# A change to a kernel

A Trainium2 kernel in raw Bass. Each change is traced through the code before it is run; then its result is given, and at the end why.

## The inputs

From the reference program:

~~~python
D_MODEL = 1024
BATCH = 1
SEQ = 256
DEPTH = 2
N_MIXERS = 2
N_RWKV_LAYERS = (DEPTH + N_MIXERS - 1) // N_MIXERS
N_DIFF_LAYERS = DEPTH // N_MIXERS
NORM_EPS = 1e-6
RW_HEAD = 64
RW_HEADS = D_MODEL // RW_HEAD
RW_WIDTH = RW_HEADS * RW_HEAD
RW_N_PROJ = 4
RW_N_MIX = 6
DECAY_LORA = max(32, int(round(1.8 * D_MODEL ** 0.5 / 32)) * 32)
ICLR_LORA = max(32, int(round(1.8 * D_MODEL ** 0.5 / 32)) * 32)
GN_EPS = 64e-5
DA_HEADS = 8
DA_QK_DIM = D_MODEL // DA_HEADS // 2
DA_V_DIM = 2 * DA_QK_DIM
DA_WIDTH = DA_HEADS * DA_V_DIM
DA_SUBLN_EPS = 1e-5
ROPE_THETA = 10000.0
Q_BLOCK = 128
PLE_DIM = 256
N_A_LAYERS = DEPTH // 2
N_B_LAYERS = DEPTH - N_A_LAYERS
D_FF = 2816
FFN_HALF = 0.5
SSM_EXPAND = 2
SSM_D_INNER = SSM_EXPAND * D_MODEL
SSM_HEAD_DIM = 64
SSM_HEADS = SSM_D_INNER // SSM_HEAD_DIM
SSM_GROUPS = 4
SSM_STATE = 128
SSM_CONV = 4
SSM_CHUNK = 256
SSM_CONV_DIM = SSM_D_INNER + 2 * SSM_GROUPS * SSM_STATE
SSM_IN_DIM = SSM_D_INNER + SSM_CONV_DIM + SSM_HEADS
def setup_inputs(seed=0):
    out = dict(first_inputs(seed))
    for name, value in second_inputs(seed + 1).items():
        if name != "x":
            out[name + "_2"] = value
    return out
def setup_inputs(seed=0):
    import zlib
    import numpy as np
    out = dict(_drawn_inputs(seed))
    spreads = {}
    factors = {'rw_w1': 8.0,
     'rw_w2': 8.0,
     'rw_k_k': 2.859,
     'rw_ln_b': 4.516,
     'da_lq1': 5.737,
     'da_lk1': 8.0,
     'da_lq2': 4.596,
     'da_lk2': 7.792,
     'pe_norm': 3.29,
     'ssm_conv_b_2': 5.06,
     'kv_norm_2': 5.269,
     'k_norm_2': 8.0,
     'attn_norm_2': 8.0,
     'q_norm_2': 8.0,
     'sinks_2': 36.324}
    for name, (base, spread) in spreads.items():
        noise = np.random.default_rng([zlib.crc32(name.encode()), seed]).standard_normal(out[name].shape)
        drawn = base * np.exp(spread * noise) if base else spread * noise
        out[name] = __import__('jax').numpy.asarray(drawn.astype(out[name].dtype))
    for name, factor in factors.items():
        out[name] = (out[name] * factor).astype(out[name].dtype)
    return out
~~~

## The kernel

This version passes the check below. Parts that the changes do not touch are left out, as marked.

~~~python
from contextlib import ExitStack
import math
import numpy as np
import concourse.bass as bass
from concourse import mybir
F32 = mybir.dt.float32
F32R = mybir.dt.float32r
ALU = mybir.AluOpType
ACT = mybir.ActivationFunctionType
X = mybir.AxisListType.X
P = 128
T = 256
TT = T // P
D = 1024
# ... lines 15 to 17 left out
COLS = 512
SLAB_K = 4
BANKS = 8
RAW_SLOTS, PART_SLOTS = 3, 3
# ... lines 22 to 25 left out
SSM_H = 32
CONV_ORDER = (4, 5, 0, 1, 2, 3)
# ... lines 28 to 87 left out
    def step(self, ins):
        ins.then_inc(self.sem, 1)
        self.n += 1
        self.last = (self.sem, self.n)
    def settle(self):
        if self.last:
            self.eng.wait_ge(*self.last)
# ... lines 95 to 275 left out
def program(nc, A, out):
# ... lines 277 to 297 left out
    with ExitStack() as ctx:
# ... lines 299 to 304 left out
        xn = sb("xn", [P, TT, D])
# ... lines 306 to 311 left out
        junk = sb("junk", [P, COLS], mybir.dt.bfloat16)
# ... lines 313 to 318 left out
        minus_half = sb("minus_half", [P, 32])
# ... lines 320 to 360 left out
        bias = sb("bias", [P, 16, T], scope=ff)
# ... lines 362 to 367 left out
        sq_tok = sb("sq_tok", [P, TT, D], scope=sw)
        sq_ch = sb("sq_ch", [P, KD, T], scope=sw)
        s_sc = sb("s_sc", [P, 2, 2, T], scope=sw)
        s_pr = sb("s_pr", [P, 2, TT, 2, T], scope=sw)
        s_at = sb("s_at", [P, 2, 3, P], scope=sw)
        s_sm = sb("s_sm", [P, 16, 8], scope=sw)
        sinks = sb("sinks", [P, 16], scope=sw)
        q_norm = sb("q_norm", [P, 64], scope=sw)
# ... lines 376 to 379 left out
        sw_stat = sb("sw_stat", [P, 2, 32], scope=sw)
# ... lines 381 to 407 left out
        gate = sb("gate", [P, TT, D], scope=da)
        rot = sb("rot", [P, TT, D], scope=da)
        q_ch = sb("q_ch", [P, KD, T], scope=da)
        k_ch = sb("k_ch", [P, KD, T], scope=da)
        expo = sb("expo", [P, 2, 2, T], scope=da)
        att = sb("att", [P, 2, TT, T], scope=da)
        att_ch = sb("att_ch", [P, 2, 3, P], scope=da)
        sm = sb("sm", [P, 8 * TT, 8], scope=da)
        lq = sb("lq", [P, 4, 64], scope=da)
        lam = sb("lam", [P, 6], scope=da)
        subln = sb("subln", [P, P], scope=da)
        da_stat = sb("da_stat", [P, 2, 16], scope=da)
# ... lines 420 to 428 left out
        ld_da, ld_ssm, ld_kv, ld_swa = sem("ld_da"), sem("ld_ssm"), sem("ld_kv"), sem("ld_swa")
# ... lines 430 to 440 left out
        def event(*name):
            key = "_".join(map(str, name))
            if key not in named:
                named[key] = sem(key)
            return named[key]
        def ready(eng, *name):
            eng.wait_ge(psum_ready, jobs[name] + 1)
        def consumed(eng, *name):
            j = jobs[name]
            eng.wait_ge(bank_free[j % BANKS], j // BANKS + 1)
        def B(*name):
            return bank[jobs[name] % BANKS]
# ... lines 453 to 463 left out
        def over(x, n):
            return x.unsqueeze(1).broadcast_to([P, n, x.shape[1]])
# ... lines 466 to 491 left out
        def _(sp):
# ... lines 493 to 511 left out
            def load_extras(s):
# ... lines 513 to 523 left out
                if s == "swa":
                    h_done(sp, stage_before.get(s))
                    sp.dma_start(sinks[:, :], A["sinks_2"][0].partition_broadcast(P)).then_inc(ld_swa, 16)
                    sp.dma_start(q_norm[:, :], A["q_norm_2"][0].partition_broadcast(P)).then_inc(ld_swa, 16)
                if s == "da":
# ... lines 529 to 531 left out
                    sp.dma_start(subln[:, :], A["da_subln"][0].partition_broadcast(P)).then_inc(ld_da, 16)
# ... lines 533 to 557 left out
        def _(pool):
            O = Order(pool, pool_step)
            def power(s, what, dst, src, n):
                pool.wait_ge(event(s, what + "_mean"), 1)
                pool.tensor_tensor(dst, src, minus_half[:, 0:n], ALU.pow).then_inc(event(s, what + "_rstd"), 1)
# ... lines 563 to 568 stand in the diff
                                   minus_half[:, 0:2], ALU.pow).then_inc(event(s, "group_rstd"), 1)
            O.step(pool.memset(minus_half[:, :], -0.5))
            O.settle()
            for s in STAGES:
                power(s, "norm", stat[:, 6:8], stat[:, 4:6], 2)
                if s == "rw":
                    power(s, "kap", hstat[:, 1, :, :].rearrange("p t h -> p (t h)"),
                          hstat[:, 0, :, :].rearrange("p t h -> p (t h)"), 32)
                    for w in range(TT):
                        for gg in range(2):
                            for l in range(7):
                                for g in (2 * gg, 2 * gg + 1):
# ... lines 581 to 589 left out
                                    pool.tensor_tensor(level_a[:, g % 2, :, :], ab[:, g % 2, :, 0, :],
                                                       over(C("levels")[:, l * P:(l + 1) * P], 4), ALU.mult) \
                                        .then_inc(event(s, "level_a"), 1)
                                if w == 1 and l == 3:
                                    for t, b in (((0, 0), (0, 1)), ((1, 0),))[gg]:
# ... lines 595 to 601 stand in the diff
                            consumed(pool, s, "xt", i, j)
                        c = slice(i * COLS, (i + 1) * COLS)
                        h8 = slice(8 * i, 8 * i + 8)
                        if i == 0:
                            pool.wait_ge(event(s, "dta"), TT)
                        pool.tensor_tensor(y_tok[:, :, c].rearrange("p t (h c) -> p t h c", c=64),
                                           xs_tok[:, :, c].rearrange("p t (h c) -> p t h c", c=64),
                                           dts[:, 5, :, h8].unsqueeze(3).broadcast_to([P, TT, 8, 64]),
                                           ALU.mult).then_inc(event(s, "x_dt"), 1)
                        pool.wait_ge(event(s, "x_dt"), i + 1)
                        for t in range(TT):
                            x8 = xs_tok[:, t, c].rearrange("p (h c) -> p h c", c=64)
                            pool.tensor_tensor(x8, x8, per_head_in[:, 2, h8].unsqueeze(2).broadcast_to([P, 8, 64]),
                                               ALU.mult).then_inc(event(s, "x_d"), 1)
                    for v in range(SSM_H // 2):
                        pool.wait_ge(event(s, "y_sum"), v + 1)
                        c = slice(v * P, (v + 1) * P)
# ... lines 619 to 623 left out
                if s == "kv":
                    power(s, "head", sw_stat[:, 1, 0:4], sw_stat[:, 0, 0:4], 4)
                    consumed(pool, s, "bias")
                    pool.dma_start(bias_dram, bias_rows[:, :]).then_inc(ld_bias, 16)
                    pool.wait_ge(ld_bias, 16)
# ... lines 629 to 635 stand in the diff
            split = [0]
            def hi_parts(name, count=99):
                while split[0] < min(gemms[name][1], gemms[name][0] + count):
                    n = split[0]
                    _, _, kn, _, cols, _ = slabs[n]
                    act.wait_ge(slab_loaded[n % RAW_SLOTS], 16 * (n // RAW_SLOTS + 1))
                    if n >= PART_SLOTS:
                        slab_released(act, n - PART_SLOTS)
                    act.activation(w_hi[:, n % PART_SLOTS, 0:kn, 0:cols], raw[:, n % RAW_SLOTS, 0:kn, 0:cols],
                                   ACT.Copy).then_inc(slab_hi, 1)
                    split[0] += 1
            def squares(s):
                h_done(act, stage_before.get(s))
                for b in range(2):
                    for t in range(TT):
                        O.step(act.activation(junk[:, :], h[:, t, b * COLS:(b + 1) * COLS], ACT.Square,
                                              accum_out=stat[:, 2 * b + t:2 * b + t + 1]))
# ... lines 653 to 656 left out
            def rstd(s, t):
                if s not in DEFERRED:
                    return 1.0
                if s not in waited_for:
                    act.wait_ge(event(s, "norm_rstd"), 1)
                    waited_for.add(s)
# ... lines 663 to 681 left out
            def rwkv(s):
# ... lines 683 to 694 left out
                def take(x, b):
                    dst = {"r": rw_r, "k": rw_k, "v": rw_v, "g": rw_gate}[x]
# ... lines 697 to 789 left out
            for s in STAGES:
# ... lines 791 to 808 left out
                elif s == "da":
# ... lines 810 to 812 left out
                    dst = [q_tok, q_tok, k_tok, k_tok, v_tok, v_tok, gate, gate]
                    for i in range(8):
                        if i < 7:
                            hi_parts((s, i + 1))
                        if i == 4:
                            act.wait_ge(event(s, "lq_dots"), 1)
                            act.activation(lam[:, 2:4], lam[:, 0:2], ACT.Exp).then_inc(event(s, "lq_exp"), 1)
                        evacuate((s, i), lambda t: dst[i][:, t, (i % 2) * COLS:(i % 2 + 1) * COLS],
# ... lines 821 to 825 left out
                                             ACT.Copy), s, "qk", i)
                    def weigh_values(hd):
                        ready(act, s, "at", hd)
                        frees(act.activation(att_ch[:, hd % 2, :, :],
# ... lines 830 to 835 stand in the diff
                    for hd in range(8):
                        for qt in range(TT):
                            u, n = hd * TT + qt, (qt + 1) * P
                            act.wait_ge(event(s, "max"), u + 1)
                            if u >= 2:
                                act.wait_ge(event(s, "att"), u - 1)
                            for c in range(2):
                                frees(act.activation(expo[:, u % 2, c, 0:n], B(s, "s", hd, qt, c)[:, 0:n], ACT.Exp,
                                                     bias=sm[:, u, 2 + c:3 + c], scale=64 ** -0.5,
# ... lines 845 to 850 stand in the diff
                        if b == 0:
                            activations(s, "dao")
                elif s == "ssm":
                    hi_parts((s, "dt"))
# ... lines 855 to 858 left out
                    hi_parts((s, "z", 0))
# ... lines 860 to 862 left out
                    act.activation(dts[:, 3], dts[:, 2], ACT.Ln, bias=1.0).then_inc(event(s, "dt_log"), 1)
                    for i in range(4):
                        hi_parts((s, "z", i + 1) if i < 3 else (s, "xb", CONV_ORDER[0]))
                        evacuate((s, "z", i), lambda t: z_tok[:, t, i * COLS:(i + 1) * COLS], ACT.Silu)
                    def group_squares(g):
                        act.wait_ge(event(s, "y_gated"), 4 * g + 4)
                        for t in range(TT):
                            act.activation(junk[:, :], y_tok[:, t, g * COLS:(g + 1) * COLS], ACT.Square,
                                           accum_out=ss_stat[:, 0, 2 * g + t:2 * g + t + 1]) \
                                .then_inc(event(s, "group_squares"), 1)
                            act.wait_ge(event(s, "group_squares"), 2 * g + t + 1)
                    def conv_out(i, j):
# ... lines 875 to 877 left out
                        for c in range(2):
                            tile_ = 4 * i + 2 * j + c
                            dst = bc[:, tile_ - 16, :] if i >= 4 else conv_sum[:, n % 2, c, :]
                            act.activation(dst, conv_sum[:, n % 2, c, :], ACT.Silu,
                                           bias=conv_b[:, tile_:tile_ + 1]).then_inc(event(s, "conv_out"), 1)
# ... lines 883 to 907 left out
                    for u in range(SSM_H // 2):
# ... lines 909 to 911 left out
                        for lo2, n2, t in ((0, T, 0), (T, P, 1)):
                            ins = act.activation(seg_slot[u % 3][:, 1, lo2:lo2 + n2],
                                                 B(s, "seg", u, 1)[:, t * P:t * P + n2], ACT.Relu,
                                                 bias=dts[:, 4, t, 2 * u + 1:2 * u + 2], scale=-1.0)
# ... lines 916 to 943 left out
                elif s == "swa":
# ... lines 945 to 956 left out
                    def window_values(pr):
                        for par in range(2):
                            ready(act, s, "at", pr, par)
                            frees(act.activation(s_at[:, par, :, :],
                                                 B(s, "at", pr, par)[:, 0:3 * P].rearrange("p (i q) -> p i q", i=3),
                                                 ACT.Copy), s, "at", pr, par)
                        ready(act, s, "o", pr)
                        frees(act.activation(xn[:, :, pr * P:(pr + 1) * P],
                                             B(s, "o", pr)[:, 0:T].rearrange("p (t c) -> p t c", t=TT),
                                             ACT.Copy), s, "o", pr)
                    for pr in range(8):
                        for qt in range(TT):
                            u, n = pr * TT + qt, (qt + 1) * P
                            act.wait_ge(event(s, "max"), u + 1)
                            if pr >= 2:
                                ready(act, s, "at", pr - 2, 1)
                            for c in range(2):
                                act.activation(s_pr[:, pr % 2, qt, c, 0:n], s_sc[:, u % 2, c, 0:n], ACT.Exp,
                                               bias=s_sm[:, u, 2 + c:3 + c],
                                               accum_out=s_sm[:, u, 4 + c:5 + c]).then_inc(event(s, "exp"), 1)
# ... lines 977 to 982 stand in the diff
                    hi_parts((s, "out", 1))
                elif s.startswith("ffn"):
                    hi_parts((s, "u", 0))
# ... lines 986 to 991 left out
                    for b, (_, cols) in enumerate(blocks):
                        hi_parts((s, "u", b))
                        hi_parts((s, "v", b))
# ... lines 995 to 1004 left out
        def _(dve):
            O = Order(dve, vec_step)
            split = [0]
            def lo_parts(name, count=99):
                while split[0] < min(gemms[name][1], gemms[name][0] + count):
                    n = split[0]
                    _, _, kn, _, cols, _ = slabs[n]
                    dve.wait_ge(slab_hi, n + 1)
                    hi = w_hi[:, n % PART_SLOTS, 0:kn, 0:cols]
                    dve.tensor_tensor(w_lo[:, n % PART_SLOTS, 0:kn, 0:cols], raw[:, n % RAW_SLOTS, 0:kn, 0:cols],
                                      hi.bitcast(F32), ALU.subtract).then_inc(slab_lo, 1)
                    split[0] += 1
# ... lines 1017 to 1023 left out
            def signal(ins, sem_, value):
                ins.then_inc(sem_, 1)
                O.last = (sem_, value)
            def frees_bank(ins, *name):
                frees(ins, *name)
                O.last = (bank_free[jobs[name] % BANKS], jobs[name] // BANKS + 1)
# ... lines 1030 to 1044 left out
            def rstd(s, t):
                if s not in waited_for:
                    dve.wait_ge(event(s, "norm_rstd"), 1)
                    waited_for.add(s)
# ... lines 1049 to 1077 left out
            def add_to_h(name, c0, scale=1.0):
                cols = gemms[name][2]
                for t in range(TT):
                    ready(dve, name, t)
                    dst = h[:, t, c0:c0 + cols]
                    frees_bank(dve.scalar_tensor_tensor(out=dst, in0=B(name, t)[:, 0:cols], scalar=scale, in1=dst,
                                                        op0=ALU.mult, op1=ALU.add), name, t)
            def rwkv(s):
# ... lines 1086 to 1094 left out
                def mix(dst, m, sem_, value):
                    for k in range(KD):
                        ins = dve.scalar_tensor_tensor(out=dst[:, k, :], in0=dx_ch[:, k, :], scalar=mu[:, m, k:k + 1],
# ... lines 1098 to 1100 left out
                    signal(ins, sem_, value)
# ... lines 1102 to 1129 left out
                def per_head(x):
                    return x.rearrange("p t h -> p (t h)").unsqueeze(2).broadcast_to(heads32)
# ... lines 1132 to 1248 left out
            for s in STAGES:
# ... lines 1250 to 1272 left out
                elif s == "da":
# ... lines 1274 to 1286 left out
                    O.step(dve.tensor_scalar(lam[:, 5:6], lam[:, 4:5], -1.0, -LAMBDA_INIT, ALU.mult, ALU.add))
                    for i, x in enumerate((q_tok, k_tok)):
                        for b in range(2):
                            consumed(dve, (s, 2 * i + b), TT - 1)
                        for t in range(TT):
                            xv = x[:, t, :].rearrange("p (g c) -> p g c", c=64)
                            rv = rot[:, t, :].rearrange("p (g c) -> p g c", c=64)
                            cos = C("cos")[:, t * 64:(t + 1) * 64].unsqueeze(1).broadcast_to([P, 16, 64])
                            sin = C("sin")[:, t * 64:(t + 1) * 64].unsqueeze(1).broadcast_to([P, 16, 64])
                            O.step(dve.tensor_tensor(rv[:, :, 0:32], xv[:, :, 32:64], sin[:, :, 0:32], ALU.mult))
                            O.step(dve.tensor_tensor(rv[:, :, 32:64], xv[:, :, 0:32], sin[:, :, 32:64], ALU.mult))
                            O.settle()
                            O.step(dve.tensor_tensor(xv, xv, cos, ALU.mult))
                            O.settle()
                            signal(dve.tensor_tensor(x[:, t, :], x[:, t, :], rot[:, t, :], ALU.add),
# ... lines 1302 to 1348 stand in the diff
                    for b in range(2):
                        add_to_h((s, "out", b), b * COLS)
                        gain_next(s, b)
                elif s == "ssm":
                    norm(s, xn, "scaled")
                    lo_parts((s, "dt"))
                    activations(s)
                    signal(dve.memset(conv_in[:, :, :, 0:3], 0.0), event(s, "padded"), 1)
                    raw_, nabs, ex, lg, one_, dt, dta, nacum = (dts[:, i] for i in range(8))
                    dve.wait_ge(ld_ssm, 16 * 5)
                    for t in range(TT):
                        ready(dve, (s, "dt"), t)
                        frees_bank(dve.tensor_tensor(raw_[:, t, :], B((s, "dt"), t)[:, 0:SSM_H],
                                                     per_head_in[:, 0, :], ALU.add), (s, "dt"), t)
# ... lines 1363 to 1390 left out
                    sums = B(s, "acum")[:, 0:TT * SSM_H].rearrange("p (t h) -> p t h", t=TT)
# ... lines 1392 to 1396 left out
                    for n, i in enumerate(CONV_ORDER):
                        if n < 5:
                            lo_parts((s, "xb", CONV_ORDER[n + 1]), PART_SLOTS)
                        for j in range(2):
                            consumed(dve, (s, "xb", i), j)
                            m = 2 * n + j
                            if m >= 2:
                                dve.wait_ge(event(s, "conv_out"), 2 * (m - 1))
                                prev = CONV_ORDER[n - 1]
                                if prev < 4:
                                    ready(dve, s, "xt", prev, j)
                            for k in range(4):
                                if k:
                                    O.settle()
                                for c in range(2):
                                    tile_ = 4 * i + 2 * j + c
                                    src, dst = conv_in[:, j, c, k:k + T], conv_sum[:, j, c, :]
                                    w_ = conv_w[:, tile_, k:k + 1]
                                    if k == 0:
                                        ins = dve.tensor_scalar(dst, src, w_, None, ALU.mult)
                                    else:
                                        ins = dve.scalar_tensor_tensor(out=dst, in0=src, scalar=w_, in1=dst,
                                                                       op0=ALU.mult, op1=ALU.add)
# ... lines 1420 to 1427 stand in the diff
                        frees_bank(dve.tensor_tensor(cb[:, g, T:T + P], B(s, "cb", g)[:, T:T + P],
                                                     C("tri")[:, 0:P], ALU.mult), s, "cb", g)
                    for j in range(2):
                        consumed(dve, s, "xt", 3, j)
                    def group_mean(g):
                        dve.wait_ge(event(s, "group_squares"), 2 * g + 2)
                        signal(dve.tensor_scalar(ss_stat[:, 0, 2 * g:2 * g + 2], ss_stat[:, 0, 2 * g:2 * g + 2],
                                                 1.0 / COLS, 1e-6, ALU.mult, ALU.add), event(s, "group_mean"), g + 1)
                    def group_scale(g):
# ... lines 1437 to 1439 left out
                        c = slice(g * COLS, (g + 1) * COLS)
                        half = slice(g % 2 * COLS, (g % 2 + 1) * COLS)
# ... lines 1442 to 1449 left out
                    for u in range(SSM_H // 2 + 2):
# ... lines 1451 to 1470 left out
                        if u >= 2:
# ... lines 1472 to 1475 left out
                            ins = dve.tensor_tensor(y_tok[:, :, c], B(s, "y", v)[:, 0:T].rearrange(
# ... lines 1477 to 1492 left out
                elif s == "kv":
# ... lines 1494 to 1496 left out
                    frees_bank(dve.tensor_copy(bias_rows[:, :], B(s, "bias")[0:16, 0:BIAS_N]), s, "bias")
# ... lines 1498 to 1518 left out
                    signal(dve.tensor_scalar(sw_stat[:, 0, 0:4], sw_stat[:, 0, 0:4], 1.0 / 64, 1e-6, ALU.mult,
                                             ALU.add), event(s, "head_mean"), 1)
                    dve.wait_ge(event(s, "head_rstd"), 1)
                    for t in range(TT):
                        for g in range(2):
                            O.step(dve.scalar_tensor_tensor(out=k_tmp[:, t, g, 0, :], in0=k_tmp[:, t, g, 0, :],
                                                            scalar=sw_stat[:, 1, 2 * t + g:2 * t + g + 1],
                                                            in1=k_norm[:, :], op0=ALU.mult, op1=ALU.mult))
                    O.settle()
                    signal(dve.tensor_copy(k_tmp[:, :, :, 1, :].rearrange("p t h c -> p (t h) c"),
                                           k_tmp[:, :, :, 0, :].rearrange("p t h c -> p (t h) c")),
                           event(s, "keys"), 1)
                elif s == "swa":
                    lo_parts((s, "q", 0))
# ... lines 1533 to 1583 stand in the diff
                    for b in range(2):
                        add_to_h((s, "out", b), b * COLS)
                        gain_next(s, b)
                elif s.startswith("ffn"):
# ... lines 1588 to 1621 left out
        def _(pe):
# ... lines 1623 to 1653 left out
            def gemm_by_channel(name, hi, lo_, need):
# ... lines 1655 to 1659 left out
                for j in range(2):
                    o = begin(name, j)
                    for c in range(2):
                        dst = o[:, c * T:(c + 1) * T]
# ... lines 1664 to 1671 left out
            def turn(name, src, k0, nk=2):
                o = begin(*name)
                for k in range(nk):
                    for t in range(TT):
                        c = (k0 + k) * P
                        mm = pe.transpose(o[:, (k * TT + t) * P:(k * TT + t + 1) * P], src[:, t, c:c + P], ident)
                end(mm)
            def turn_activations(s, tag=None, wait=None):
                if wait:
                    wait()
                for i in range(4):
                    if wait is None and i % 2 == 0:
                        pe.wait_ge(event(s, "scaled"), 2 * (i // 2 + 1) if s in DEFERRED else TT)
                    turn((tag or s, "turn", i), xn, 2 * i)
# ... lines 1686 to 1706 left out
            def rwkv(s):
# ... lines 1708 to 1732 left out
                for w in range(TT):
                    for gg in range(2):
# ... lines 1735 to 1806 left out
                        for g in pair:
                            consumed(pe, s, "u", w, g)
                            o = begin(s, "y", w, g)
                            for pp in range(2):
# ... lines 1811 to 1814 left out
                                for par in range(2):
                                    c = 64 * par
                                    dst = o[:, pp * P + c:pp * P + c + 64]
# ... lines 1818 to 1838 left out
            for s in STAGES:
# ... lines 1840 to 1851 left out
                elif s == "da":
# ... lines 1853 to 1859 left out
                    def weigh_values(hd):
                        pe.wait_ge(event(s, "att"), 2 * (hd + 1))
# ... lines 1862 to 1872 left out
                    for hd in range(8):
                        for qt in range(TT):
                            for c in range(2):
                                o = begin(s, "s", hd, qt, c)
                                rows_ = slice(64 * c, 64 * c + 64)
                                pe.matmul(o[:, 0:(qt + 1) * P], q_ch[rows_, hd, qt * P:(qt + 1) * P],
                                          k_ch[rows_, hd, 0:(qt + 1) * P], start=True, stop=False)
                                end(pe.matmul(o[:, qt * P:(qt + 1) * P], ident, C("causal"), start=False, stop=True))
# ... lines 1881 to 1887 stand in the diff
                    turn_activations(s)
                    gemm((s, "dt"), x_hi[0], x_lo[0], turned(s))
                    dta = dts[:, 6]
                    for i in range(4):
# ... lines 1892 to 1898 left out
                    def turn_conv(i):
                        n = CONV_ORDER.index(i)
# ... lines 1901 to 1919 left out
                    for u in range(SSM_H // 2 + 2):
# ... lines 1921 to 1927 left out
                        if u >= 2:
# ... lines 1929 to 1932 left out
                            for c in range(2):
                                x_ = slice((2 * v + c) * 64, (2 * v + c + 1) * 64)
                                w_ = seg_slot[v % 3][:, c, :]
                                pe.matmul(o[:, c * 64:c * 64 + 64], w_[:, 0:P], y_tok[:, 0, x_], start=True, stop=True)
                                dst = o[:, P + c * 64:P + c * 64 + 64]
# ... lines 1938 to 1965 left out
                                           C("flip"), start=True, stop=True)
                    end(mm)
                elif s == "swa":
# ... lines 1969 to 1976 stand in the diff
                    def window_values(pr):
                        pe.wait_ge(event(s, "att"), 4 * (pr + 1))
                        for par in range(2):
                            o = begin(s, "at", pr, par)
                            for i, (qt, kt) in enumerate(((0, 0), (1, 0), (1, 1))):
                                mm = pe.transpose(o[:, i * P:(i + 1) * P],
                                                  s_pr[:, pr % 2, qt, par, kt * P:(kt + 1) * P], ident)
                            end(mm)
                        o = begin(s, "o", pr)
                        for par in range(2):
                            consumed(pe, s, "at", pr, par)
# ... lines 1988 to 2057 left out
~~~

## The check

Each version is built for the chip and then run in the instruction-level simulator with its race detector on. The run must end, and the outputs must be finite and agree with the reference within bounds. A version can fail by a data race, a semaphore race, a deadlock, NaN or inf, wrong values, a read of memory that it has not written, or a refusal by the build. The simulator fills memory that was never written with NaN and refuses most reads of bytes that still belong to an earlier tile. The race detector takes semaphore waits and drains, with what follows from them, as order. Queue order serves between TensorE's matmuls and transposes, except in the row-tile case below; on another engine it does not order a compute instruction's write after an earlier compute instruction's read, whatever the distance. It also counts as data races, when nothing orders them, two engines on one PSUM bank and 32-partition quadrant, reads included; two matmuls from different row tiles of one tiling mode into one bank and quadrant; and two Pool instructions in which different Q7 cores both read or both write the same 16 partitions, the cores being counted from each operand's start partition. A wait on an engine's compute instruction covers its earlier compute instructions. Most reads of SBUF or PSUM bytes last written under another tensor's name are refused, padding included.

## Change 1, to the kernel above

~~~diff
--- before.py
+++ after.py
@@ -563,6 +563,10 @@
             def group_power(s, t, b):
                 h8 = slice(8 * b, 8 * b + 8)
                 power(s, "group%d%d" % (t, b), hstat[:, 1, t, h8], hstat[:, 2, t, h8], 8)
+            def half_power(s, dst, n, b):
+                pool.wait_ge(event(s, "head_mean"), b + 1)
+                pool.tensor_tensor(dst[:, 1, b * n:(b + 1) * n], dst[:, 0, b * n:(b + 1) * n],
+                                   minus_half[:, 0:n], ALU.pow).then_inc(event(s, "head_rstd"), 1)
             def ssm_group_power(s, g):
                 pool.wait_ge(event(s, "group_mean"), g + 1)
                 pool.tensor_tensor(ss_stat[:, 1, 2 * g:2 * g + 2], ss_stat[:, 0, 2 * g:2 * g + 2],
@@ -595,7 +599,15 @@
                                         group_power(s, t, b)
                     group_power(s, 1, 1)
                 if s == "da":
-                    power(s, "head", da_stat[:, 1, :], da_stat[:, 0, :], 16)
+                    for hd in range(8):
+                        consumed(pool, s, "o", hd)
+                        if hd == 0:
+                            pool.wait_ge(event(s, "gate_gained"), 1)
+                        c = slice(hd * P, (hd + 1) * P)
+                        pool.tensor_tensor(xn[:, :, c], xn[:, :, c], gate[:, :, c], ALU.mult) \
+                            .then_inc(event(s, "head_gated"), 1)
+                        if hd in (5, 7):
+                            half_power(s, da_stat, 8, hd // 7)
                 if s == "ssm":
                     for i in range(4):
                         for j in range(2):
@@ -629,7 +641,8 @@
                     pool.dma_start(bias[:, :, :], bass.AP(bias_dram.tensor, 0, [[1, P], [BIAS_N, 16], [1, T]])) \
                         .then_inc(ld_bias, 16)
                 if s == "swa":
-                    power(s, "head", sw_stat[:, 1, :], sw_stat[:, 0, :], 32)
+                    for b in range(2):
+                        half_power(s, sw_stat, 16, b)
         @block.scalar
         def _(act):
             O = Order(act, act_step)
@@ -830,6 +843,11 @@
                                              B(s, "at", hd)[:, 0:3 * P].rearrange("p (i q) -> p i q", i=3),
                                              ACT.Copy), s, "at", hd)
                         ready(act, s, "o", hd)
+                        for t in range(TT):
+                            n = 8 * (hd // 4) + 4 * t + hd % 4
+                            act.activation(junk[:, 0:P], B(s, "o", hd)[:, t * P:(t + 1) * P], ACT.Square,
+                                           accum_out=da_stat[:, 0, n:n + 1]).then_inc(event(s, "head_squares"), 1)
+                            act.wait_ge(event(s, "head_squares"), 2 * hd + t + 1)
                         frees(act.activation(xn[:, :, hd * P:(hd + 1) * P],
                                              B(s, "o", hd)[:, 0:T].rearrange("p (t c) -> p t c", t=TT),
                                              ACT.Copy), s, "o", hd)
@@ -845,6 +863,8 @@
                                                      accum_out=sm[:, u, 4 + c:5 + c]), s, "s", hd, qt, c)
                         if hd:
                             weigh_values(hd - 1)
+                        if hd == 4:
+                            hi_parts((s, "out", 0), PART_SLOTS)
                     weigh_values(7)
                     for b in range(2):
                         hi_parts((s, "out", b))
@@ -977,6 +997,8 @@
                             act.activation(s_sm[:, u, 0:2], s_sm[:, u, 0:2], ACT.Exp).then_inc(event(s, "exp"), 1)
                         if pr:
                             window_values(pr - 1)
+                        if pr == 4:
+                            hi_parts((s, "out", 0), PART_SLOTS)
                     window_values(7)
                     hi_parts((s, "out", 0))
                     activations(s, "swao")
@@ -1302,47 +1324,60 @@
                                    event(s, "roped"), 2 * i + t + 1)
                         lo_parts((s, 5 + i))
                     lo_parts((s, 7))
-                    for u in range(8 * TT):
-                        hd, qt = u // TT, u % TT
-                        n = (qt + 1) * P
-                        for c in range(2):
-                            ready(dve, s, "s", hd, qt, c)
-                            O.step(dve.tensor_reduce(sm[:, u, c:c + 1], B(s, "s", hd, qt, c)[:, 0:n], X, ALU.max))
-                        O.settle()
-                        signal(dve.tensor_scalar(sm[:, u, 2:4], sm[:, u, 0:2], -(64 ** -0.5), None, ALU.mult),
-                               event(s, "max"), u + 1)
-                        for c in range(2):
-                            consumed(dve, s, "s", hd, qt, c)
-                        O.step(dve.reciprocal(sm[:, u, 6:8], sm[:, u, 4:6]))
-                        O.settle()
-                        O.step(dve.tensor_scalar(sm[:, u, 7:8], sm[:, u, 7:8], lam[:, 5:6], None, ALU.mult))
-                        O.settle()
-                        O.step(dve.tensor_scalar(expo[:, u % 2, 1, 0:n], expo[:, u % 2, 1, 0:n], sm[:, u, 7:8],
-                                                 None, ALU.mult))
-                        O.settle()
-                        if hd >= 2 and qt == 0:
-                            ready(dve, s, "at", hd - 2)
-                        signal(dve.scalar_tensor_tensor(out=att[:, hd % 2, qt, 0:n], in0=expo[:, u % 2, 0, 0:n],
-                                                        scalar=sm[:, u, 6:7], in1=expo[:, u % 2, 1, 0:n],
-                                                        op0=ALU.mult, op1=ALU.add), event(s, "att"), u + 1)
-                    consumed(dve, s, "o", 7)
-                    O.step(dve.tensor_tensor(rot[:, :, :], xn[:, :, :], xn[:, :, :], ALU.mult))
-                    O.settle()
-                    heads = rot[:, :, :].rearrange("p t (h c) -> p (t h) c", c=P)
-                    O.step(dve.tensor_reduce(da_stat[:, 0, :], heads, X, ALU.add))
-                    O.settle()
-                    signal(dve.tensor_scalar(da_stat[:, 0, :], da_stat[:, 0, :], 1.0 / P, 1e-5, ALU.mult, ALU.add),
-                           event(s, "head_mean"), 1)
                     consumed(dve, (s, 7), TT - 1)
                     gv = gate[:, :, :].rearrange("p t (h c) -> p (t h) c", c=P)
-                    xv = xn[:, :, :].rearrange("p t (h c) -> p (t h) c", c=P)
-                    O.step(dve.tensor_tensor(gv, gv, subln[:, :].unsqueeze(1).broadcast_to([P, 16, P]), ALU.mult))
                     O.settle()
-                    O.step(dve.tensor_tensor(xn[:, :, :], xn[:, :, :], gate[:, :, :], ALU.mult))
-                    dve.wait_ge(event(s, "head_rstd"), 1)
-                    O.settle()
-                    signal(dve.tensor_tensor(xv, xv, da_stat[:, 1, :].unsqueeze(2).broadcast_to([P, 16, P]),
-                                             ALU.mult), event(s, "heads"), 1)
+                    signal(dve.tensor_tensor(gv, gv, subln[:, :].unsqueeze(1).broadcast_to([P, 16, P]), ALU.mult),
+                           event(s, "gate_gained"), 1)
+                    def heads_mean(b):
+                        dve.wait_ge(event(s, "head_squares"), 8 * (b + 1))
+                        c = slice(8 * b, 8 * b + 8)
+                        signal(dve.tensor_scalar(da_stat[:, 0, c], da_stat[:, 0, c], 1.0 / P, 1e-5, ALU.mult, ALU.add),
+                               event(s, "head_mean"), b + 1)
+                    def heads_scaled(b):
+                        dve.wait_ge(event(s, "head_gated"), 4 * (b + 1))
+                        dve.wait_ge(event(s, "head_rstd"), b + 1)
+                        for t in range(TT):
+                            xv = xn[:, t, b * COLS:(b + 1) * COLS].rearrange("p (h c) -> p h c", c=P)
+                            n = 8 * b + 4 * t
+                            signal(dve.tensor_tensor(xv, xv, da_stat[:, 1, n:n + 4].unsqueeze(2).broadcast_to(
+                                [P, 4, P]), ALU.mult), event(s, "heads"), 2 * b + t + 1)
+                    for u in range(8 * TT + 1):
+                        if u < 8 * TT:
+                            hd, qt = u // TT, u % TT
+                            n = (qt + 1) * P
+                            for c in range(2):
+                                ready(dve, s, "s", hd, qt, c)
+                                O.step(dve.tensor_reduce(sm[:, u, c:c + 1], B(s, "s", hd, qt, c)[:, 0:n], X, ALU.max))
+                            O.settle()
+                            signal(dve.tensor_scalar(sm[:, u, 2:4], sm[:, u, 0:2], -(64 ** -0.5), None, ALU.mult),
+                                   event(s, "max"), u + 1)
+                        if u == 8:
+                            lo_parts((s, "out", 0), PART_SLOTS - 1)
+                        if u == 11:
+                            heads_mean(0)
+                        if u:
+                            v = u - 1
+                            hd, qt = v // TT, v % TT
+                            n = (qt + 1) * P
+                            for c in range(2):
+                                consumed(dve, s, "s", hd, qt, c)
+                            O.step(dve.reciprocal(sm[:, v, 6:8], sm[:, v, 4:6]))
+                            O.settle()
+                            O.step(dve.tensor_scalar(sm[:, v, 7:8], sm[:, v, 7:8], lam[:, 5:6], None, ALU.mult))
+                            O.settle()
+                            O.step(dve.tensor_scalar(expo[:, v % 2, 1, 0:n], expo[:, v % 2, 1, 0:n], sm[:, v, 7:8],
+                                                     None, ALU.mult))
+                            O.settle()
+                            if hd >= 2 and qt == 0:
+                                ready(dve, s, "at", hd - 2)
+                            signal(dve.scalar_tensor_tensor(out=att[:, hd % 2, qt, 0:n], in0=expo[:, v % 2, 0, 0:n],
+                                                            scalar=sm[:, v, 6:7], in1=expo[:, v % 2, 1, 0:n],
+                                                            op0=ALU.mult, op1=ALU.add), event(s, "att"), v + 1)
+                        if u == 15:
+                            heads_scaled(0)
+                    heads_mean(1)
+                    heads_scaled(1)
                     lo_parts((s, "out", 0))
                     activations(s, "dao")
                     lo_parts((s, "out", 1))
@@ -1420,8 +1455,8 @@
                                     if k < 3 or c == 0:
                                         O.step(ins)
                             signal(ins, event(s, "convolved"), m + 1)
-                        if n < 5:
-                            lo_parts((s, "xb", CONV_ORDER[n + 1]))
+                            if n < 5:
+                                lo_parts((s, "xb", CONV_ORDER[n + 1]))
                     for g in range(4):
                         ready(dve, s, "cb", g)
                         O.step(dve.tensor_tensor(cb[:, g, 0:T], B(s, "cb", g)[:, 0:T], C("tri"), ALU.mult))
@@ -1533,51 +1568,68 @@
                     activations(s)
                     mean_square(s)
                     lo_parts((s, "q", 1))
+                    dve.wait_ge(ld_swa, 32)
+                    def queries_scaled(b):
+                        dve.wait_ge(event(s, "head_rstd"), b + 1)
+                        O.settle()
+                        signal(dve.tensor_tensor(per_head(sq_tok, b), per_head(sq_tok, b),
+                                                 per_head(sw_stat, b)[:, 1].unsqueeze(3).broadcast_to([P, TT, 8, 64]),
+                                                 ALU.mult), event(s, "queries"), b + 1)
+                    def per_head(x, b):
+                        if x is sw_stat:
+                            return x[:, :, 16 * b:16 * b + 16].rearrange("p i (t h) -> p i t h", t=TT)
+                        return x[:, :, b * COLS:(b + 1) * COLS].rearrange("p t (h c) -> p t h c", c=64)
                     for b in range(2):
                         consumed(dve, (s, "q", b), TT - 1)
-                    dve.wait_ge(ld_swa, 32)
-                    def sw_heads(x):
-                        return x[:, :, :].rearrange("p t (h c) -> p (t h) c", c=64)
-                    O.step(dve.tensor_tensor(xn[:, :, :], sq_tok[:, :, :], sq_tok[:, :, :], ALU.mult))
-                    O.settle()
-                    O.step(dve.tensor_reduce(sw_stat[:, 0, :], sw_heads(xn), X, ALU.add))
-                    O.settle()
-                    signal(dve.tensor_scalar(sw_stat[:, 0, :], sw_stat[:, 0, :], 1.0 / 64, 1e-6, ALU.mult, ALU.add),
-                           event(s, "head_mean"), 1)
-                    O.step(dve.tensor_tensor(sw_heads(sq_tok), sw_heads(sq_tok), over(q_norm[:, :], 32), ALU.mult))
-                    dve.wait_ge(event(s, "head_rstd"), 1)
-                    O.settle()
-                    signal(dve.tensor_tensor(sw_heads(sq_tok), sw_heads(sq_tok),
-                                             sw_stat[:, 1, :].unsqueeze(2).broadcast_to([P, 32, 64]), ALU.mult),
-                           event(s, "queries"), 1)
+                        c = slice(b * COLS, (b + 1) * COLS)
+                        O.step(dve.tensor_tensor(xn[:, :, c], sq_tok[:, :, c], sq_tok[:, :, c], ALU.mult))
+                        O.settle()
+                        O.step(dve.tensor_reduce(per_head(sw_stat, b)[:, 0], per_head(xn, b), X, ALU.add))
+                        O.settle()
+                        sums = sw_stat[:, 0, 16 * b:16 * b + 16]
+                        signal(dve.tensor_scalar(sums, sums, 1.0 / 64, 1e-6, ALU.mult, ALU.add),
+                               event(s, "head_mean"), b + 1)
+                        for t in range(TT):
+                            q8 = per_head(sq_tok, b)[:, t]
+                            O.step(dve.tensor_tensor(q8, q8, over(q_norm[:, :], 8), ALU.mult))
+                        if b:
+                            queries_scaled(b - 1)
+                    queries_scaled(1)
                     dve.wait_ge(ld_bias, 32)
-                    for u in range(8 * TT):
-                        pr, qt = u // TT, u % TT
-                        n = (qt + 1) * P
-                        if u >= 2:
-                            dve.wait_ge(event(s, "exp"), 3 * (u - 1))
-                        for c in range(2):
-                            ready(dve, s, "s", pr, qt, c)
-                            frees_bank(dve.scalar_tensor_tensor(
-                                out=s_sc[:, u % 2, c, 0:n], in0=B(s, "s", pr, qt, c)[:, 0:n], scalar=64 ** -0.5,
-                                in1=bias[:, 2 * pr + c, 0:n], op0=ALU.mult, op1=ALU.add), s, "s", pr, qt, c)
-                        O.settle()
-                        m_, sink = s_sm[:, u, 6:8], sinks[:, 2 * pr:2 * pr + 2]
-                        O.step(dve.tensor_reduce(m_, s_sc[:, u % 2, :, 0:n], X, ALU.max))
-                        O.settle()
-                        O.step(dve.tensor_tensor(m_, m_, sink, ALU.max))
-                        O.settle()
-                        O.step(dve.tensor_scalar(s_sm[:, u, 2:4], m_, -1.0, None, ALU.mult))
-                        signal(dve.tensor_tensor(s_sm[:, u, 0:2], sink, m_, ALU.subtract), event(s, "max"), u + 1)
-                        dve.wait_ge(event(s, "exp"), 3 * (u + 1))
-                        O.step(dve.tensor_tensor(s_sm[:, u, 4:6], s_sm[:, u, 4:6], s_sm[:, u, 0:2], ALU.add))
-                        O.settle()
-                        O.step(dve.reciprocal(s_sm[:, u, 6:8], s_sm[:, u, 4:6]))
-                        O.settle()
-                        for c in range(2):
-                            v = s_pr[:, pr % 2, qt, c, 0:n]
-                            signal(dve.tensor_scalar(v, v, s_sm[:, u, 6 + c:7 + c], None, ALU.mult),
-                                   event(s, "att"), 2 * u + c + 1)
+                    for u in range(8 * TT + 1):
+                        if u < 8 * TT:
+                            pr, qt = u // TT, u % TT
+                            n = (qt + 1) * P
+                            if u >= 2:
+                                dve.wait_ge(event(s, "exp"), 3 * (u - 1))
+                            for c in range(2):
+                                ready(dve, s, "s", pr, qt, c)
+                                frees_bank(dve.scalar_tensor_tensor(
+                                    out=s_sc[:, u % 2, c, 0:n], in0=B(s, "s", pr, qt, c)[:, 0:n], scalar=64 ** -0.5,
+                                    in1=bias[:, 2 * pr + c, 0:n], op0=ALU.mult, op1=ALU.add), s, "s", pr, qt, c)
+                            O.settle()
+                            m_, sink = s_sm[:, u, 6:8], sinks[:, 2 * pr:2 * pr + 2]
+                            O.step(dve.tensor_reduce(m_, s_sc[:, u % 2, :, 0:n], X, ALU.max))
+                            O.settle()
+                            O.step(dve.tensor_tensor(m_, m_, sink, ALU.max))
+                            O.settle()
+                            O.step(dve.tensor_scalar(s_sm[:, u, 2:4], m_, -1.0, None, ALU.mult))
+                            signal(dve.tensor_tensor(s_sm[:, u, 0:2], sink, m_, ALU.subtract), event(s, "max"), u + 1)
+                        if u == 10:
+                            lo_parts((s, "out", 0), PART_SLOTS - 1)
+                        if u:
+                            v = u - 1
+                            pr, qt = v // TT, v % TT
+                            n = (qt + 1) * P
+                            dve.wait_ge(event(s, "exp"), 3 * (v + 1))
+                            O.step(dve.tensor_tensor(s_sm[:, v, 4:6], s_sm[:, v, 4:6], s_sm[:, v, 0:2], ALU.add))
+                            O.settle()
+                            O.step(dve.reciprocal(s_sm[:, v, 6:8], s_sm[:, v, 4:6]))
+                            O.settle()
+                            for c in range(2):
+                                w_ = s_pr[:, pr % 2, qt, c, 0:n]
+                                signal(dve.tensor_scalar(w_, w_, s_sm[:, v, 6 + c:7 + c], None, ALU.mult),
+                                       event(s, "att"), 2 * v + c + 1)
                     lo_parts((s, "out", 0))
                     activations(s, "swao")
                     lo_parts((s, "out", 1))
@@ -1881,7 +1933,9 @@
                         if hd:
                             weigh_values(hd - 1)
                     weigh_values(7)
-                    turn_activations(s, "dao", lambda: pe.wait_ge(event(s, "heads"), 1))
+                    for i in range(4):
+                        pe.wait_ge(event(s, "heads"), 2 * (i // 2 + 1))
+                        turn(("dao", "turn", i), xn, 2 * i)
                     for b in range(2):
                         gemm((s, "out", b), x_hi[0], x_lo[0], turned("dao"))
                 elif s == "ssm":
@@ -1969,8 +2023,8 @@
                     turn_activations(s)
                     for b in range(2):
                         gemm((s, "q", b), x_hi[0], x_lo[0], turned(s))
-                    pe.wait_ge(event(s, "queries"), 1)
                     for i in range(4):
+                        pe.wait_ge(event(s, "queries"), i // 2 + 1)
                         turn((s, "qt", i), sq_tok, 2 * i)
                     consumed(pe, s, "qt", 3)
                     consumed(pe, "kv", "kt")
~~~

### Trace

1. The diff, in order.
 - Pool: `half_power` waits `head_mean` b+1, reads `dst[:, 0]`, writes `dst[:, 1]`, raises `head_rstd`.
 - Pool da: eight in-place products `xn *= gate`, raising `head_gated`; `half_power` at hd 5 and 7.
 - Pool swa: two `half_power` calls of 16 columns.
 - ACT da: `Square` from bank "o" into `junk`, accumulating into `da_stat[:, 0, n]`, raising `head_squares`.
 - ACT da and swa: `hi_parts((s, "out", 0), PART_SLOTS)` at hd 4 and pr 4.
 - DVE da: `gate_gained`, `heads_mean`, `heads_scaled`; the unit loop becomes a 17-trip skewed pipeline, with `lo_parts` at u 8.
 - DVE ssm: `lo_parts` moves into the j loop.
 - DVE swa: halved query norm, skewed loop, `lo_parts` at u 10.
 - PE: "dao" turns wait `heads` 2 or 4; "qt" turns wait `queries` 1 or 2.

2. `half_power` indices. For da, n = 8: b = 0 covers columns 0:8 and b = 1 covers 8:16 of `da_stat` [P, 2, 16]. For swa, n = 16 covers 0:16 and 16:32 of [P, 2, 32]. `minus_half` has 32 columns, all set at the start of the Pool program and settled. The operands are SBUF, which Pool may access. In da, `hd // 7` gives 0 at hd 5 and 1 at hd 7. The indices hold.

3. Pool products. `consumed(pool, s, "o", hd)` waits for the bank release carried by the ACT copy that writes `xn[:, :, c]`, and `gate_gained` covers the DVE write of `gate`. Read and write of `xn` are the same slice in one instruction, and each head has its own 128 columns. Does the later DVE scale race? `heads_scaled(b)` waits `head_gated` 4(b+1): 4 for heads 0 to 3, 8 for heads 4 to 7. Pool is strict FIFO, and a wait on a compute instruction covers its earlier compute instructions, so this closes.

4. ACT squares. Is n consistent with its reader? hd 0: t 0 gives 0, t 1 gives 4. hd 3: 3 and 7. hd 4: 8 and 12. hd 7: 11 and 15. `heads_scaled` takes n = 8b + 4t, four columns, for heads 4b to 4b+3, which agrees. `head_squares` reaches 8 after hd 3 and 16 after hd 7, matching `8 * (b + 1)`. ACT reads bank "o" after `ready`, and the release hangs on the later copy. Each square is followed by a wait on its own increment, so successive writes of `junk` here are ordered.

5. The skewed da loop on DVE, first trips. u 0: reduces, `max` 1, no second half. u 1: `max` 2, then v 0: `consumed` of s(0,0,c), which ACT releases once `max` is 1; `att` 1. On ACT, u 2 waits `max` 3 and `att` 1. DVE raises `max` 3 at its u 2, after `att` 1 at its u 1. `expo[:, u % 2]` is therefore rewritten by ACT only after unit u−2 is folded. These trips run.

6. Middle trip, u = 8. DVE raises `max` to 9. Next it meets
 `if u == 8: lo_parts((s, "out", 0), PART_SLOTS - 1)`,
 and only then `if u:` with v = 7, which would raise `att` 8. So on arrival `att` stands at 7 and `max` at 9. Inside `lo_parts`, the first slab n of (da, out, 0) does `dve.wait_ge(slab_hi, n + 1)`. Who raises that count?

7. Only ACT's `hi_parts` raises `slab_hi`, one per slab in order. The earlier da calls go as far as `hi_parts((s, i + 1))` with i = 6, that is (s, 7). The next printed call is the new one:
 `if hd == 4: hi_parts((s, "out", 0), PART_SLOTS)`.
 It sits at the level of `for qt`, after `weigh_values(hd - 1)`, so it follows both query tiles of hd 4, units 8 and 9, and `weigh_values(3)`.

8. Can ACT get there while DVE stands at u 8? Unit 8: `max` 9 is met, `att` u−1 = 7 is met. Unit 9: `act.wait_ge(event(s, "max"), u + 1)` needs `max` 10. DVE raises 10 at its u 9, which is after the `lo_parts` of u 8. Unit 9 also needs `att` 8, which DVE raises in the second half of u 8, also after `lo_parts`. Both are behind the blocked wait.

9. Is there a further route? `weigh_values(3)` on ACT needs PE's transposes, and PE waits `att` 2(3+1) = 8, again not yet raised. So ACT waits for DVE and DVE waits for ACT, and each engine's program is in order. The cycle depends on no timing.

10. Could the slabs already be split? `split` advances only through `hi_parts`; in the printed da code no earlier call names "out". Lines 821 to 825 are left out and lie between the i loop and `weigh_values`; the visible tail is the "qk" evacuation. Nothing printed there touches the "out" slabs, and the new call at hd 4 would do nothing if they were already split. The count argument does not empty the DVE loop either: `min(gemms[name][1], gemms[name][0] + 2)` exceeds the gemm's first slab, and `split` on DVE stands at the end of (s, 7).

11. The swa counterpart, for comparison. `lo_parts` is at u 10. By then DVE has raised `max` 11, and at its u 9 it finished v = 8, so `att` is 18. ACT at pr 4 needs `max` 9 and 10, and `window_values(3)` needs `att` 16 through PE. All are met before the wait, so this pipeline proceeds. `exp` counts three per unit: the v wait 3(v+1) and the reuse wait 3(u−1) agree with ACT's two plus one increments.

12. Other da waits. `heads_mean(0)` at u 11 needs `head_squares` 8, from `weigh_values(3)` on ACT, which needs `att` 8 and `max` 10: earlier trips, so it closes. `heads_scaled(0)` at u 15 needs `head_rstd` 1, which Pool issues after the product of hd 5. That head's `consumed` comes from ACT's `weigh_values(5)` at hd 6, units 12 and 13, which needs `max` 14 and, through PE, `att` 12. Both are raised before u 15.

13. swa query norm. `sw_stat` column 16b + 8t + h is written through `per_head` and read with the same rearrangement. `queries_scaled(b - 1)` waits `head_rstd` b, fed by `head_mean` b from the same trip's predecessor. PE's "qt" turns wait 1, 1, 2, 2, and turns 0 and 1 read channels 0 to 511. Sound.

14. ssm. `lo_parts((s, "xb", next))` after j = 0 comes earlier than before. A gemm of 8 K tiles at `SLAB_K = 4` and 512 columns has 2 slabs, already covered by the preceding call with `PART_SLOTS` = 3, so the moved call finds nothing to do.

15. Weighing. The one fault is the da cycle: DVE at u 8 waits for `slab_hi` of the "out" slabs, while ACT reaches that split only after `max` 10 and `att` 8, both issued later by DVE. It is met on every schedule, with no race or wrong read found ahead of it. The forecast is a deadlock in the da stage; the left-out lines are the remaining uncertainty.

Verdict before the run: it deadlocks (chance of passing: 3 in 100).

### Result

The version deadlocked.

~~~text
DeadlockException: Deadlock detected!
simulate(): machine quiescent with 18 timeline(s) still parked — deadlock:
  core 0 I-1554: parked on SemWait { wait: SyncWait { sync_type: semaphore, id: 195, ant_name: Some("da_max"), wait_mode: sem_ge_imm, wait_value: Some(10), wait_reg: None }, receive_overhead_ns: 4 }
  core 0 I-170: parked on SemWait { wait: SyncWait { sync_type: semaphore, id: 117, ant_name: Some("slab_lo"), wait_mode: sem_ge_imm, wait_value: Some(43), wait_reg: None }, receive_overhead_ns: 0 }
  core 0 I-3786: parked on SemWait { wait: SyncWait { sync_type: semaphore, id: 116, ant_name: Some("slab_hi"), wait_mode: sem_ge_imm, wait_value: Some(43), wait_reg: None }, receive_overhead_ns: 7 }
  core 0 I-743: parked on SemWait { wait: SyncWait { sync_type: semaphore, id: 127, ant_name: Some("bank_free7"), wait_mode: sem_ge_imm, wait_value: Some(42), wait_reg: None }, receive_overhead_ns: 35 }
[cut]
~~~

## Trying a fix

Steps 6 to 9 found this fault. The message's `da_max` 10 is ACT's wait for unit 9; `slab_hi` 43 is DVE's wait inside `lo_parts` at u 8. The repair tried here puts that call after `max` 10 and `att` 8, as u 10 does in swa.

~~~diff
--- before.py
+++ after.py
@@ -1353,5 +1353,5 @@
                             signal(dve.tensor_scalar(sm[:, u, 2:4], sm[:, u, 0:2], -(64 ** -0.5), None, ALU.mult),
                                    event(s, "max"), u + 1)
-                        if u == 8:
+                        if u == 10:
                             lo_parts((s, "out", 0), PART_SLOTS - 1)
                         if u == 11:
~~~

At u 10 DVE has already raised `max` 11 and `att` 9. ACT's units 8 and 9 and PE's `weigh_values(3)` can then finish, so ACT reaches `hi_parts` at hd 4 and raises `slab_hi`. `heads_mean(0)` stays behind it at u 11, and the slab counts do not change. The main risk is a race or second deadlock in the later da, ssm or swa changes, none of which this run passed through; left-out lines add some doubt. Chance of passing: 86 in 100.

The patched version passed the check.

The run confirms that the da stage finishes with the split at u 10, and the check finds no second fault in the later da, ssm or swa lines; the patched version was not run on a chip. This cures the fault: both raised counts now precede the wait. By the same counts, u 9 would also do, with `max` 10 and `att` 8. The patch keeps the early split, two trips later, and gives up no other part of the change.

## Why change 1 failed

The rule comes from the code: each engine's program is in order, so a wait cannot precede, on its own engine, a signal that its producer needs first. Before the change, DVE's `lo_parts((s, "out", 0))` stood after the whole unit loop, so every `max` and `att` was raised before DVE waited for the "out" slabs. The Trainium skill's page on debugging hangs lists unsatisfiable semaphore waits as a cause, so a chip would hang too (not run).

The trace in hindsight. Steps 6 to 8 decided it, and they hold. Step 10's doubt about left-out lines is settled: the "out" slabs were not split earlier. Step 14's slab count of 2 rests on left-out slab construction. Step 11's view that swa proceeds at u 10 was not reached by the failing version; the patched version leaves that line as it was and passes.

To carry over. When a wait on another engine's work is added or moved earlier, in a skewed loop or anywhere else, list the semaphore values this engine has already raised there and compare them with every value the producer must pass before it signals.
